# A change to a kernel

A Trainium2 kernel in Tile. Each change is traced through the code before it is run; then its result is given, and at the end why.

## The reference

~~~python
import numpy as np
def setup_inputs():
    batch, m, k, n = 16, 512, 512, 512
    return {
        "a": np.random.randn(batch, k, m).astype(np.float32),
        "b": np.random.randn(batch, k, n).astype(np.float32),
    }
def reference(a: np.ndarray, b: np.ndarray) -> np.ndarray:
    return np.matmul(a.transpose(0, 2, 1), b).astype(np.float32)
import numpy as _np_drawn
_drawn = setup_inputs
def setup_inputs():
    _np_drawn.random.seed(125490926)
    return _drawn()
~~~

## The kernel

This version passes the check below.

~~~python
from contextlib import ExitStack
import concourse.bass as bass
import concourse.tile as tile
from concourse import bass_utils, mybir
from concourse._compat import with_exitstack
@with_exitstack
def kernel_body(
    ctx: ExitStack,
    tc: tile.TileContext,
    a: bass.AP,
    b: bass.AP,
    out: bass.AP,
):
    nc = tc.nc
    P = 128
    batch, K, M = a.shape
    _, _, N = b.shape
    f32 = mybir.dt.float32
    bf = mybir.dt.bfloat16
    G = 2
    Q = P // G
    R = K // Q
    V = 2
    RV = R // V
    T = M // P
    H = T // 2
    pairs = batch // G
    in_v = [x.rearrange("(pair g) (q r) m -> pair (g q) r m", g=G, r=R) for x in (a, b)]
    in0_v = [x.rearrange("batch (p r) m -> batch p r m", r=RV) for x in (a, b)]
    top_v = [x[0][0:P].rearrange("p m -> p () m") for x in (a, b)]
    low_v = [x[0][P:K].rearrange("(p r) m -> p r m", r=RV - 1) for x in (a, b)]
    out_v = out.rearrange("(pair g) (c t) n -> pair c g t n", g=G, t=T)
    NX = 4
    NO = pairs - 1
    pool = ctx.enter_context(tc.tile_pool(name="sb", bufs=1))
    psum = ctx.enter_context(tc.tile_pool(name="ps", bufs=1, space=bass.MemoryType.PSUM))
    done = pool.tile([1, 96], f32, name="done")
    dve_done, act_done = done[:, 0:2 * pairs], done[:, 2 * pairs:3 * pairs]
    x_ts = [pool.tile([P, R, M], f32, name=f"x{j}") for j in range(NX)]
    abf_ts = [pool.tile([P, RV, M], bf, name=f"abf{v}") for v in range(V)]
    bbf_ts = [pool.tile([P, RV, N], bf, name=f"bbf{v}") for v in range(V)]
    o_ts = [pool.tile([P, G, T, N], f32, name=f"o{j}") for j in range(NO)]
    ps_ts = [[psum.tile([P, 2, N], f32, name=f"ps{g}{h}") for h in range(H)] for g in range(G)]
    s_x = [tc.alloc_semaphore(f"s_x{j}") for j in range(NX)]
    s_f = [tc.alloc_semaphore(f"s_f{j}") for j in range(2)]
    s_h = tc.alloc_semaphore("s_h")
    s_o0 = tc.alloc_semaphore("s_o0")
    s_o = tc.alloc_semaphore("s_o")
    s_in = tc.alloc_semaphore("s_in")
    s_cast = tc.alloc_semaphore("s_cast")
    s_v = tc.alloc_semaphore("s_v")
    s_mm = tc.alloc_semaphore("s_mm")
    s_ev = [tc.alloc_semaphore(f"s_ev{h}") for h in range(H)]
    s_out = tc.alloc_semaphore("s_out")
    with tc.tile_critical(no_gpsimd_drain=True):
        for j in range(2):
            nc.sync.dma_start(x_ts[j][:, 0:1, :], top_v[j]).then_inc(s_f[j], 16)
            nc.sync.dma_start(x_ts[j][:, 1:RV, :], low_v[j]).then_inc(s_f[j], 16)
        for j in range(2):
            nc.sync.dma_start(x_ts[j][:, RV:R, :], in0_v[j][1]).then_inc(s_x[j], 16)
        for n in range(2, 2 * pairs):
            if n >= NX:
                nc.sync.wait_ge(s_in, n - NX + 1)
            src, x = in_v[n % 2][n // 2], x_ts[n % NX]
            if n < 2 * pairs - 1:
                nc.sync.dma_start(x[:], src).then_inc(s_x[n % NX], 16)
            else:
                nc.sync.dma_start(x[:, 0:RV, :], src[:, 0:RV, :]).then_inc(s_h, 16)
                nc.sync.dma_start(x[:, RV:R, :], src[:, RV:R, :]).then_inc(s_x[n % NX], 16)
        nc.sync.wait_ge(s_h, 16)
        for i in range(pairs - 1):
            nc.sync.wait_ge(s_out, i + 1)
            nc.sync.dma_start(out_v[i], o_ts[i % NO][:]).then_inc(s_o if i else s_o0, 16)
        for u in range(G):
            if u:
                nc.vector.wait_ge(s_mm, H)
            for j, bf_ts in enumerate((abf_ts, bbf_ts)):
                nc.vector.wait_ge(s_x[j] if u else s_f[j], 16 if u else 32)
                nc.vector.tensor_copy(
                    out=bf_ts[0][:], in_=x_ts[j][:, u * RV:(u + 1) * RV, :]
                ).then_inc(s_cast, 1)
                if u == G - 1:
                    nc.vector.memset(dve_done[:, j:j + 1], 0.0).then_inc(s_in, 1)
        for i in range(1, pairs):
            for v in range(V):
                if i == 1 and v == 0:
                    nc.vector.wait_ge(s_mm, G * H)
                if i > 1 and v == 0:
                    nc.vector.wait_ge(s_v, G * (i - 1))
                if i > 1 and v == 1:
                    nc.vector.wait_ge(s_mm, G * H * i)
                for n in (2 * i, 2 * i + 1):
                    last = n == 2 * pairs - 1
                    if last and v == 0:
                        nc.vector.wait_ge(s_h, 16)
                    if last and v == 1 or not last and v == 0:
                        nc.vector.wait_ge(s_x[n % NX], 16 * (n // NX + 1))
                    nc.vector.tensor_copy(
                        out=(bbf_ts if n % 2 else abf_ts)[v][:],
                        in_=x_ts[n % NX][:, v * RV:(v + 1) * RV, :],
                    ).then_inc(s_cast, 1)
                    if v == V - 1:
                        nc.vector.memset(dve_done[:, n:n + 1], 0.0).then_inc(s_in, 1)
        for h in range(H):
            nc.tensor.sem_inc(s_ev[h], 1)
        with nc.tensor.Fori(0, G):
            a_m = abf_ts[0][:].rearrange("p r (c t) -> p r t c", t=T)
            nc.tensor.wait_ge(s_cast, 2).then_inc(s_cast, -2)
            for t in range(T):
                h = t // 2
                if t % 2 == 0:
                    nc.tensor.wait_ge(s_ev[h], 1).then_inc(s_ev[h], -1)
                for r in range(RV):
                    mm = nc.tensor.matmul(
                        ps_ts[0][h][:, t % 2, :],
                        a_m[:, r, t],
                        bbf_ts[0][:, r, :],
                        start=(r == 0),
                        stop=(r == RV - 1),
                    )
                if t % 2:
                    mm.then_inc(s_mm, 1)
        with nc.tensor.Fori(0, pairs - 1):
            for v in range(V):
                nc.tensor.wait_ge(s_cast, 2).then_inc(s_cast, -2)
                for t in range(T):
                    h = t // 2
                    if v == 0 and t % 2 == 0:
                        nc.tensor.wait_ge(s_ev[h], 1).then_inc(s_ev[h], -1)
                    for r in range(RV):
                        for g in range(G):
                            rows = slice(g * Q, (g + 1) * Q)
                            a_m = abf_ts[v][rows, r, :].rearrange("p (c t) -> p t c", t=T)
                            mm = nc.tensor.matmul(
                                ps_ts[g][h][:, t % 2, :],
                                a_m[:, t],
                                bbf_ts[v][rows, r, :],
                                start=(v == 0 and r == 0),
                                stop=(v == V - 1 and r == RV - 1),
                            )
                            if v == 0 and t == T - 1 and r == RV - 1:
                                mm.then_inc(s_v, 1)
                            if v == V - 1 and t % 2 and r == RV - 1:
                                mm.then_inc(s_mm, 1)
        for i in range(pairs):
            if i == NO:
                nc.scalar.wait_ge(s_o0, 16)
            if i == 0:
                for g in range(G):
                    for h in range(H):
                        nc.scalar.wait_ge(s_mm, H * g + h + 1)
                        nc.scalar.copy(
                            out=o_ts[0][:, g, 2 * h:2 * h + 2, :], in_=ps_ts[0][h][:]
                        ).then_inc(s_ev[h], 1)
            for h in range(H if i else 0):
                for g in range(G):
                    nc.scalar.wait_ge(s_mm, G * H * i + G * h + g + 1)
                    ev = nc.scalar.copy(
                        out=o_ts[i % NO][:, g, 2 * h:2 * h + 2, :], in_=ps_ts[g][h][:]
                    )
                ev.then_inc(s_ev[h], 1)
            nc.scalar.memzero(act_done[:, i:i + 1]).then_inc(s_out, 1)
    with tc.tile_critical(sync_engine=mybir.EngineType.Pool, no_gpsimd_drain=True):
        nc.gpsimd.wait_ge(s_o0, 16)
        nc.gpsimd.wait_ge(s_o, 16 * (pairs - 2))
    tc.no_sync_barrier()
    nc.sync.dma_start(out_v[pairs - 1], o_ts[(pairs - 1) % NO][:])
_INS = ['a', 'b']
_OUTS = [((16, 512, 512), 'float32')]
def kernel(**inputs):
    import numpy as _np
    import concourse.bacc as _bacc
    import concourse.tile as _tile
    from concourse import mybir as _mybir
    from concourse.bass_utils import run_bass_kernel_spmd as _run
    nc = _bacc.Bacc("TRN2", target_bir_lowering=False, num_devices=1)
    arrays, args = {}, []
    for name in _INS:
        a = _np.ascontiguousarray(inputs[name])
        if a.dtype.kind in "iu":
            a = a.astype(_np.int64)
        arrays[f"in_{name}_dram"] = a
        args.append(nc.dram_tensor(f"in_{name}_dram", a.shape, _mybir.dt.from_np(a.dtype), kind="ExternalInput").ap())
    for i, (shape, dtype) in enumerate(_OUTS):
        dt = _mybir.dt.from_np(_np.dtype(dtype))
        args.append(nc.dram_tensor(f"out_{i}_dram", shape, dt, kind="ExternalOutput").ap())
    with _tile.TileContext(nc) as tc:
        kernel_body(tc, *args)
    r = _run(nc, [arrays], core_ids=[0])
    got = tuple(r.results[0][f"out_{i}_dram"] for i in range(len(_OUTS)))
    return got[0]
~~~

## The check

Each version is built for the chip and then run in the instruction-level simulator with its race detector on. The run must end, and the outputs must be finite and agree with the reference within bounds. A version can fail by a data race, a semaphore race, a deadlock, NaN or inf, wrong values, a read of memory that it has not written, or a refusal by the build. The simulator fills memory that was never written with NaN and refuses most reads of bytes that still belong to an earlier tile. Tile gives a tile its slot at its first write; tiles of one tag take their slots in the order in which the code first writes them, while other ready work may be reordered; a deadlock over slots is found when the kernel is built. The race detector takes semaphore waits and drains, with what follows from them, as order. Queue order serves between TensorE's matmuls and transposes, except in the row-tile case below; on another engine it does not order a compute instruction's write after an earlier compute instruction's read, whatever the distance. It also counts as data races, when nothing orders them, two engines on one PSUM bank and 32-partition quadrant, reads included; two matmuls from different row tiles of one tiling mode into one bank and quadrant; and two Pool instructions in which different Q7 cores both read or both write the same 16 partitions, the cores being counted from each operand's start partition. A wait on an engine's compute instruction covers its earlier compute instructions. Most reads of SBUF or PSUM bytes last written under another tensor's name are refused, padding included.

## Change 1, to the kernel above

~~~diff
--- before.py
+++ after.py
@@ -52,9 +52,10 @@
     s_mm = tc.alloc_semaphore("s_mm")
     s_ev = [tc.alloc_semaphore(f"s_ev{h}") for h in range(H)]
     s_out = tc.alloc_semaphore("s_out")
+    nc.sync.dma_start(x_ts[0][:, 0:1, :], top_v[0])
     with tc.tile_critical(no_gpsimd_drain=True):
         for j in range(2):
-            nc.sync.dma_start(x_ts[j][:, 0:1, :], top_v[j]).then_inc(s_f[j], 16)
+            if j: nc.sync.dma_start(x_ts[j][:, 0:1, :], top_v[j]).then_inc(s_f[j], 16)
             nc.sync.dma_start(x_ts[j][:, 1:RV, :], low_v[j]).then_inc(s_f[j], 16)
         for j in range(2):
             nc.sync.dma_start(x_ts[j][:, RV:R, :], in0_v[j][1]).then_inc(s_x[j], 16)
~~~

### Trace

1. The diff in order.
   - Hunk line 1 adds `nc.sync.dma_start(x_ts[0][:, 0:1, :], top_v[0])` before the first critical section. It touches buffer x0, row slot 0, and carries no `then_inc`.
   - Hunk line 2 puts `if j:` before the whole statement `nc.sync.dma_start(x_ts[j][:, 0:1, :], top_v[j]).then_inc(s_f[j], 16)`. This touches the issue of that DMA for j = 0 and the increment on `s_f[0]`.
   - No shape, pool tag or PSUM bank is altered.

2. Shapes and legality of the moved DMA. K = 512, Q = 64, R = 8, RV = 4, P = 128. `top_v[0]` is a[0] rows 0 to 127, viewed as [128, 1, 512]. The destination `x_ts[0][:, 0:1, :]` is [128, 1, 512] f32. Both sides are f32, so there is no cast on the SP queue. The kernel also issues its last store with `nc.sync.dma_start` outside a critical section, so the form is one Tile orders by itself. The shapes agree.

3. Are the bytes of x0 still all written? Slot 0 comes from the moved DMA, slots 1 to 3 from `low_v[0]` (rows 128 to 511, [128, 3, 512]), and slots 4 to 7 from `in0_v[0][1]`. These are disjoint row slots of the same tile name. No hole opens, and the writes do not overlap each other.

4. Is the moved DMA ordered with its reader? The reader is the first `tensor_copy` of `x_ts[0][:, 0:4, :]`, inside the critical section. The moved DMA is traced by Tile on the same tile, so Tile's own dependency tracking must order the section after it. That order would use Tile's own semaphore, not `s_f[0]`, which belongs to the kernel through `alloc_semaphore`. Whatever Tile does there leaves the count on `s_f[0]` unchanged.

5. The count on `s_f`. The places that increment it are the two DMA lines of the first loop.
   - j = 0: the guarded line is skipped, as `if 0` is false; the second line adds 16. Total for `s_f[0]`: 16.
   - j = 1: both lines are issued, each adding 16. Total for `s_f[1]`: 32.
   - The later loops use `s_x`, `s_h`, `s_o0` and `s_o`. None adds to `s_f`.

6. The waits on `s_f`. The vector line is `nc.vector.wait_ge(s_x[j] if u else s_f[j], 16 if u else 32)`. At u = 0, j = 0 it asks for `s_f[0]` >= 32. At u = 0, j = 1 it asks for `s_f[1]` >= 32. At u = 1 it asks for 16 on `s_x[j]`. Does the u = 0, j = 0 wait have another source for its second 16? The Trainium skill's DMA page has a DMA's semaphore climb to its full 16 on completion, so the `low_v[0]` DMA alone brings exactly 16. Step 5 finds no other. The value stops at 16 and the wait for 32 is never met.

7. What stands behind that wait. It is the first wait on the vector queue; no cast has been issued, so `s_cast` stays at 0. TensorE passes its `sem_inc` on `s_ev` and stops at `wait_ge(s_cast, 2)` in the first `Fori` trip. ScalarE stops at `wait_ge(s_mm, 1)`. SP issues n = 2 and n = 3 into x2 and x3 without a wait, then at n = 4 stops at `wait_ge(s_in, 1)`, since `s_in` is incremented only by vector memsets at u = 1 and later. Pool's `wait_ge(s_o0, 16)` needs a store that SP cannot reach. No engine left can raise `s_f[0]`.

8. Could a race be reported before the stop? What runs is the loads into x0, x1, x2 and x3, each to separate bytes, and the `sem_inc` on `s_ev`. No compute access reaches SBUF or PSUM, and no refill of x0 is issued. The remaining waits on `s_x`, `s_h` and `s_v` are as they were and are not reached. Nothing is found here.

9. Weighing. The moved transfer itself has legal operands and covers its bytes. Its 16 on `s_f[0]` left with it, while the wait for 32 stayed. That shortfall is certain on every schedule and comes before any computation, so the forecast is that the kernel stops at the vector engine's first wait, with every other engine stalled in turn.

Verdict before the run: it deadlocks (chance of passing: 2 in 100).

### Result

The version deadlocked.

~~~text
DeadlockException: Deadlock detected!
simulate(): machine quiescent with 19 timeline(s) still parked — deadlock:
  core 0 I-132: parked on SemWait { wait: SyncWait { sync_type: semaphore, id: 104, ant_name: Some("s_f0"), wait_mode: sem_ge_imm, wait_value: Some(32), wait_reg: None }, receive_overhead_ns: 7 }
  core 0 I-219: parked on SemWait { wait: SyncWait { sync_type: semaphore, id: 110, ant_name: Some("s_cast"), wait_mode: sem_ge_imm, wait_value: Some(2), wait_reg: None }, receive_overhead_ns: 12 }
  core 0 I-316: parked on SemWait { wait: SyncWait { sync_type: semaphore, id: 112, ant_name: Some("s_mm"), wait_mode: sem_ge_imm, wait_value: Some(1), wait_reg: None }, receive_overhead_ns: 8 }
[cut]
~~~

## Trying a fix

Steps 5 and 6 found this: I-132, parked on `s_f0` for 32, is the first vector wait, and the waits on `s_cast` for 2 and `s_mm` for 1 follow from it. The wait must ask for 16 at j = 0 and 32 at j = 1.

~~~diff
--- before.py
+++ after.py
@@ -77,5 +77,5 @@
                 nc.vector.wait_ge(s_mm, H)
             for j, bf_ts in enumerate((abf_ts, bbf_ts)):
-                nc.vector.wait_ge(s_x[j] if u else s_f[j], 16 if u else 32)
+                nc.vector.wait_ge(s_x[j] if u else s_f[j], 16 if u else 16 * (j + 1))
                 nc.vector.tensor_copy(
                     out=bf_ts[0][:], in_=x_ts[j][:, u * RV:(u + 1) * RV, :]
~~~

The one DMA that still raises `s_f[0]` brings 16, which the wait now accepts; `s_f[1]` still needs 32 from its two. The one DMA's count no longer includes the moved load's own 16; Tile orders the critical section after that load, on the shared tile x0. That order most likely reaches the vector engine, as the section uses the tile. Chance of passing: 88 in 100.

The patched version passed the check.

The pass confirms the count: 16 on `s_f[0]` meets the patched wait, and no race over the moved load was reported. The patch cures the fault and keeps the change whole; it was not run on a chip. The kernel's own count no longer includes that load's 16; Tile orders the section after that load. The cause's "must ask for 16" is too strong: `low_v[0]` could instead have added 32 for j = 0.

## Why change 1 failed

The deciding rule is arithmetic in the code, with the Trainium skill's DMA page: a DMA's full completion count is the 16 asked for, so a wait needs that much from each DMA it counts. Before the change two counted loads per `s_f[j]` matched the constant 32. A chip would be harmed too (not run): by that page and the hang guide's unsatisfiable waits, the same wait would never be met.

The trace in hindsight. The forecast was right. Steps 5 and 6 decided it, and the printed lines bear out the stalls that step 7 gives for the vector engine, TensorE and ScalarE; no printed line shows those of SP and Pool. Step 4's order before the section was not settled by the deadlock; the patched version's pass with the race detector on agrees with it. Step 8 agrees with a deadlock being what was reported.

To carry over. When a DMA is moved or guarded, recount every increment of its semaphore against each wait's constant, since an ordering that a framework adds for the moved transfer does not raise the kernel's own count.
